# A change to a kernel

A Trainium2 kernel in Tile. Each change is traced through the code before it is run; then its result is given, and at the end why.

## The inputs

From the reference program:

~~~python
D_MODEL = 2048
BATCH = 1
SEQ = 256
DEPTH = 1
GDN_HEADS = 8
GDN_HEAD_DIM = 128
GDN_WIDTH = GDN_HEADS * GDN_HEAD_DIM
CONV_WIDTH = 4
GDN_CHUNK = 64
MOBA_HEADS = 8
MOBA_HEAD_DIM = 128
MOBA_WIDTH = MOBA_HEADS * MOBA_HEAD_DIM
MOBA_BLOCK = 256
MOBA_TOPK = 3
MOBA_QCHUNK = 128
NORM_EPS = 1e-6
NEG_INF = -1e30
SPLITS = (3 * GDN_WIDTH, GDN_WIDTH, GDN_HEADS, GDN_HEADS, 3 * MOBA_WIDTH, MOBA_WIDTH, D_MODEL, D_MODEL)
IN_WIDTH = 3 * GDN_WIDTH + GDN_WIDTH + 2 * GDN_HEADS + 3 * MOBA_WIDTH + MOBA_WIDTH + 2 * D_MODEL
kernel_name = "hybrid_gdn_moba_gated_merge"
_drawn_inputs = setup_inputs
def setup_inputs(seed: int = 0) -> dict:
    key = jax.random.key(seed)
    ks = jax.random.split(key, 12)
    f32 = jnp.float32
    x = jax.random.normal(ks[0], (BATCH, SEQ, D_MODEL), f32)
    pre_norm_w = 1.0 + 0.05 * jax.random.normal(ks[1], (DEPTH, D_MODEL), f32)
    w_in = jax.random.normal(ks[2], (DEPTH, D_MODEL, IN_WIDTH), f32) * (D_MODEL ** -0.5)
    conv_w = jax.random.normal(ks[3], (DEPTH, CONV_WIDTH, 3 * GDN_WIDTH), f32) * (CONV_WIDTH ** -0.5)
    a_log = jnp.log(jax.random.uniform(ks[4], (DEPTH, GDN_HEADS), f32, minval=1.0, maxval=16.0))
    dt = jnp.exp(jax.random.uniform(ks[5], (DEPTH, GDN_HEADS), f32, minval=np.log(1e-3), maxval=np.log(1e-1)))
    dt_bias = dt + jnp.log(-jnp.expm1(-dt))
    gdn_norm_w = 1.0 + 0.05 * jax.random.normal(ks[6], (DEPTH, GDN_HEAD_DIM), f32)
    w_branch_a = jax.random.normal(ks[7], (DEPTH, GDN_WIDTH, D_MODEL), f32) * (GDN_WIDTH ** -0.5)
    w_branch_b = jax.random.normal(ks[8], (DEPTH, MOBA_WIDTH, D_MODEL), f32) * (MOBA_WIDTH ** -0.5)
    w_out = jax.random.normal(ks[9], (DEPTH, D_MODEL, D_MODEL), f32) * (D_MODEL ** -0.5)
    post_norm_w = 1.0 + 0.05 * jax.random.normal(ks[10], (DEPTH, D_MODEL), f32)
    return {"x": x, "pre_norm_w": pre_norm_w, "w_in": w_in, "conv_w": conv_w, "a_log": a_log,
            "dt_bias": dt_bias, "gdn_norm_w": gdn_norm_w, "w_branch_a": w_branch_a,
            "w_branch_b": w_branch_b, "w_out": w_out, "post_norm_w": post_norm_w}
def setup_inputs(seed=0):
    import zlib
    import numpy as np
    out = dict(_drawn_inputs(seed))
    spreads = {}
    factors = {}
    for name, (base, spread) in spreads.items():
        noise = np.random.default_rng([zlib.crc32(name.encode()), seed]).standard_normal(out[name].shape)
        drawn = base * np.exp(spread * noise) if base else spread * noise
        out[name] = __import__('jax').numpy.asarray(drawn.astype(out[name].dtype))
    for name, factor in factors.items():
        out[name] = (out[name] * factor).astype(out[name].dtype)
    return out
~~~

## The kernel

This version passes the check below. Parts that the changes do not touch are left out, as marked.

~~~python
from contextlib import ExitStack
import concourse.bass as bass
import concourse.tile as tile
from concourse import mybir
from concourse.masks import make_identity
from concourse._compat import with_exitstack
F32 = mybir.dt.float32
F32R = mybir.dt.float32r
BF16 = mybir.dt.bfloat16
AF = mybir.ActivationFunctionType
ALU = mybir.AluOpType
AX = mybir.AxisListType
P = 128
EPS = 1e-6
NEG = -1e30
WARM = 2
WARM2 = 1
STATS = 1, 2, 4, 5
PG_WAIT = 3.5
PGT_WAIT = 0.5
D_WAIT = 7
SC_WAIT = 4
T_WAIT = (5, 4, 4, 4)
M_WAIT = 2
W_WAIT = 5
L_WAIT = 4.5
LC_WAIT = 5.5
INV = (0.6, 2)
SLOW = 8
V_WAIT = 8
SV_WAIT = 1
OS_WAIT = 3
# ... lines 33 to 36 left out
ORDER = (
    "q0 mv0 zg0 q1 kq2 kq3 zg1 v0 v1 v2 ga0 zm0 zm1 mv1 v3 mk0 mk1 mk2 mk3 ga1 ga2 ua0 ua1"
).split()
class Halves:
    def __init__(self, *halves):
        self.halves = halves
    def __getitem__(self, i):
        p, k, *rest = i
        n = self.halves[0].shape[1]
        first = k.start if isinstance(k, slice) else k
        o = first // n * n
        k = slice(k.start - o, k.stop - o) if isinstance(k, slice) else k - o
        return self.halves[first // n][(p, k, *rest)]
class Queue:
    def __init__(self):
        self.items = []
        self.wait = 0.0
    def add(self, gen):
        self.items.append(gen)
    def tick(self):
        self.wait -= 0.5
        while self.items and self.wait <= 1e-6:
            try:
                self.wait += next(self.items[0])
            except StopIteration:
                self.items.pop(0)
        if not self.items:
            self.wait = 0.0
    def drain(self):
        while self.items:
            self.tick()
# ... lines 68 to 83 left out
):
    nc = tc.nc
    B, S, D = x.shape
    NT = S // P
    KT = D // P
    H = a_log.shape[1]
    HD = gdn_norm_w.shape[1]
    GW = H * HD
    NTAP = conv_w.shape[1]
    assert B == 1 and NT == 2 and HD == P and H == 8
    xf = x.rearrange("b s d -> (b s) d")
    of = out.rearrange("b s d -> (b s) d")
# ... lines 96 to 99 left out
    CQ, CK, CV, CZ = 0, GW, 2 * GW, 3 * GW
    CMQ = 4 * GW + 2 * H
    CMK, CMV, CMZ = CMQ + GW, CMQ + 2 * GW, CMQ + 3 * GW
    CGA = CMQ + 4 * GW
    CGB = CGA + D
    cst = ctx.enter_context(tc.tile_pool(name="cst", bufs=1))
    big = ctx.enter_context(tc.tile_pool(name="big", bufs=1))
    wraw = ctx.enter_context(tc.tile_pool(name="wraw", bufs=3))
    wspl = ctx.enter_context(tc.tile_pool(name="wspl", bufs=3))
    wk = ctx.enter_context(tc.tile_pool(name="wk", bufs=2))
    dram = ctx.enter_context(tc.tile_pool(name="dram", bufs=1, space=bass.MemoryType.DRAM))
    early = ExitStack()
    wf = early.enter_context(tc.tile_pool(name="wf", bufs=8))
    acc = ctx.enter_context(tc.tile_pool(name="acc", bufs=4, space=bass.MemoryType.PSUM))
    aux = ctx.enter_context(tc.tile_pool(name="aux", bufs=4, space=bass.MemoryType.PSUM))
    def acc_tile(name):
        return acc.tile([P, 512], F32, tag="acc", name=name)
    def aux_tile(name):
        return aux.tile([P, 512], F32, tag="aux", name=name)
    gq, vq, mq = Queue(), Queue(), Queue()
    aq, bq = [Queue(), Queue()], [Queue(), Queue()]
    after = [0]
    extra = []
    held = []
    def tick():
        after[0] -= 0.5
        for q in (gq, vq, mq, *(() if held else aq + bq), *extra):
            q.tick()
    pin = tc.keep_in_program_order
    def mm(*args, **kwargs):
        return pin(nc.tensor.matmul(*args, **kwargs))
    def tr(*args):
        return pin(nc.tensor.transpose(*args))
    NCV = 3 * GW // P
    nba = 2 * H
    ZG = (0, 348, 696, GW + nba)
    ZW, ZBA = ZG[3] - ZG[2], GW - ZG[2]
    nrow = cst.tile([KT, P], F32, name="nrow")
    rawk = [big.tile([P, KT // 2, 512], F32, tag=f"g{i}", name=f"rawf_k{i}") for i in range(2)]
    ones = cst.tile([P, P], F32, name="ones")
# ... lines 140 to 149 left out
    prow = big.tile([P, P], F32, tag="ga", name="prow")
    xall = big.tile([P, NT, D], F32, tag="u1", name="x")
    xs = [xall[:, t, :] for t in range(NT)]
    for c in range(KT // 2):
        for t in range(NT):
            cs = slice(c * 256, (c + 1) * 256)
            nc.sync.dma_start(xs[t][:, cs], xf[t * P : (t + 1) * P, cs])
        for k in range(2 * c, 2 * c + 2):
            c0 = 0 if k else P
            nc.sync.dma_start(rawk[k // 8][:, k % 8, c0:], w_in[k * P : (k + 1) * P, CK + c0 : CK + 512])
    ident = cst.tile([P, P], F32, name="ident")
    make_identity(nc, ident)
    rstd = cst.tile([P, NT], F32, name="rstd")
    epst = cst.tile([P, 1], F32, name="epst")
    nc.vector.memset(epst, EPS)
    pin(nc.scalar.copy(rstd, epst.to_broadcast([P, NT])))
    nc.vector.memset(prow, 0.0)
    nc.sync.dma_start(prow[0 : NTAP * NCV, :], conv_w.rearrange("o t (m p) -> (o t m) p", p=P))
    nc.sync.dma_start(prow[NTAP * NCV : NTAP * NCV + 1, :], gdn_norm_w)
    adrow = cst.tile([1, nba], F32, name="adrow")
    nc.sync.dma_start(adrow[:, :H], a_log)
    nc.sync.dma_start(adrow[:, H:], dt_bias)
    mask_t = cst.tile([P, P], F32, name="mask_t")
    nc.gpsimd.memset(mask_t, 0.0)
    nc.gpsimd.affine_select(
        out=mask_t, in_=mask_t, compare_op=ALU.is_ge, fill=NEG, base=0, pattern=[[1, P]], channel_multiplier=-1
    )
    tri_u = cst.tile([P, P], F32, name="tri_u")
    nc.gpsimd.memset(tri_u, 1.0)
    nc.gpsimd.affine_select(
        out=tri_u, in_=tri_u, compare_op=ALU.is_ge, fill=0.0, base=0, pattern=[[1, P]], channel_multiplier=-1
    )
    mask_m = cst.tile([P, 2 * P], F32, name="mask_m")
    nc.gpsimd.memset(mask_m, 0.0)
    nc.gpsimd.affine_select(
        out=mask_m[:, P:],
        in_=mask_m[:, P:],
        compare_op=ALU.is_ge,
        fill=NEG,
        base=0,
        pattern=[[-1, P]],
        channel_multiplier=1,
    )
    xps = [cst.tile([P, NTAP - 1 + S], F32, name=f"xp_{i}") for i in range(3)]
    for xp in xps:
        nc.gpsimd.memset(xp[:, 0 : NTAP - 1], 0.0)
    xpi = [0]
    splits, fourth = [0], []
    def split(raw, shape, name):
        splits[0] += 1
        pool = fourth[0] if fourth and splits[0] % 4 == 0 else wspl
        hi = pool.tile(shape, F32R, tag="hi", name=f"hi_{name}")
        lo = pool.tile(shape, F32R, tag="lo", name=f"lo_{name}")
        nc.scalar.copy(hi, raw)
        nc.vector.tensor_tensor(lo, raw, hi.bitcast(F32), op=ALU.subtract)
        return hi, lo
    ncol = cst.tile([P, KT], F32, name="ncol")
    hT = Halves(*(big.tile([P, KT // 2, 2 * S], F32R, tag=f"hT{i}", name=f"hT_{i}") for i in range(2)))
    ssx = cst.tile([P, NT, 4], F32, name="ssx")
    def turn(c):
        pts = [aux_tile(f"hTp_{c}_{i}") for i in range(1 if c else 2)]
        pts = [pts[0][:, :S], pts[-1][:, S:]]
        for k in range(2):
            for t in range(NT):
                f = (2 * c + k) * P
                tr(pts[k][:, t * P : (t + 1) * P], xs[t][:, f : f + P], ident)
        return pts
    def turned(c, pt):
        hi = wspl.tile([P, 2, 512], F32R, tag="hi", name=f"hi_k0_{c}")
        lo = wspl.tile([P, 2, 512], F32R, tag="lo", name=f"lo_k0_{c}")
        for i in range(2):
# ... lines 221 to 237 left out
            )
            parts.append((hi[:, i], lo[:, i]))
    def stats(c):
        cs = slice(c * 512, (c + 1) * 512)
        for t in range(NT):
            j0 = wk.tile([P, 512], BF16, tag="jy", name=f"jx_{c}_{t}")
            if t == 0:
                pin(nc.scalar.activation(j0, xs[t][:, cs], AF.Square, accum_out=ssx[:, t, c : c + 1]))
            else:
                pin(
                    nc.vector.scalar_tensor_tensor(
                        j0, xs[t][:, cs], 1.0, xs[t][:, cs], op0=ALU.mult, op1=ALU.mult, accum_out=ssx[:, t, c : c + 1]
                    )
                )
    nrstd = cst.tile([P, NT], F32, name="nrstd")
    qscale = cst.tile([P, NT], F32, name="qscale")
    dgs = [wf.tile([P, P], F32, tag="f256", name=f"dg_{t}") for t in range(NT)]
    def root():
        pin(nc.scalar.activation(rstd, rstd, AF.Sqrt, bias=epst, scale=1.0 / D))
    def factors():
        pin(nc.vector.reciprocal(rstd, rstd))
        pin(nc.vector.tensor_scalar_mul(nrstd, rstd, -1.0))
        pin(nc.vector.tensor_scalar_mul(qscale, rstd, float(HD) ** -0.5))
        for t in range(NT):
            pin(nc.vector.tensor_scalar_mul(dgs[t], ident, rstd[:, t : t + 1]))
    parts = []
    def first_products(k, part):
        for m in range(4):
            ms, pt = slice(m * P, (m + 1) * P), pfirst[m]
            if (k, m) == (0, 0):
                if part == 0:
                    (h, l), x = (p[:, ms] for p in parts[0]), hT[:, 0, :]
                    mm(pt[:, :S], h, x[:, :S], start=False, stop=False)
                    mm(pt[:, :S], l, x[:, :S], start=False, stop=False)
                    mm(pt[:, S:], h, x[:, S:], start=False, stop=False)
            elif part == 0:
                mm(pt, parts[k][0][:, ms], hT[:, k, :], start=(k == 0), stop=False)
            else:
                mm(pt[:, :S], parts[k][1][:, ms], hT[:, k, :S], start=False, stop=(k == KT - 1))
    pnc = aux_tile("pnc")
    tr(pnc[:, :KT], nrow, ident[:KT, :KT])
    pin(nc.vector.tensor_copy(ncol, pnc[:, :KT]))
    pt = turn(0)
    for i in range(WARM2):
        mm(warm[:, :P], ones, ones, start=True, stop=True)
    turned(0, pt)
    for c in range(KT // 2):
        for i, part in ((0, 0), (0, 1), (1, 0), (1, 1)):
            if (i, part) == ((1, 0), (0, 1), (0, 0), (0, 1))[min(c, 3)] and 2 * c + 2 < KT:
                if c < 3 or c % 2:
                    pts = [turn(c + 1 + j) for j in range(1 if c < 3 else 2)]
                if c == STATS[-1] + 1:
                    factors()
                turned(c + 1, pts.pop(0))
                if c == STATS[-1]:
                    root()
            if (i, part) == (0, c < 2) and c in STATS:
                stats(STATS.index(c))
                if c == STATS[-1]:
                    pin(nc.vector.tensor_reduce(rstd, ssx, axis=AX.X, op=ALU.add))
            first_products(2 * c + i, part)
    rrow = cst.tile([P, S], F32, name="rrow")
    prr = aux_tile("prr")
    for t in range(NT):
        mm(prr[:, t * P : (t + 1) * P], ones, dgs[t], start=True, stop=True)
    nc.vector.tensor_copy(rrow, prr[:, :S])
    pcol = cst.tile([P, P], F32, name="pcol")
    pcp = aux_tile("pcp")
    tr(pcp[:, :P], prow, ident)
    mm(pcp[:, P : P + nba], ones[0:1, :], adrow, start=True, stop=True)
    nc.vector.tensor_copy(pcol, pcp[:, :P])
    nad = cst.tile([P, nba], F32, name="nad")
    nc.vector.tensor_copy(nad, pcp[:, P : P + nba])
    na, dtb = nad[:, :H], nad[:, H:]
    def proj_t(col, name):
        pts = [acc_tile(f"a_{name}_{m}") for m in range(2)]
        for kb in range(2):
            raw = wraw.tile([P, 8, 256], F32, tag="raw", name=f"raw_{name}_{kb}")
            nc.sync.dma_start(
                raw, w_in[kb * 1024 : (kb + 1) * 1024, col : col + 256].rearrange("(k p) c -> p k c", p=P)
            )
            for m in range(2):
                hi, lo = split(raw[:, :, m * P : (m + 1) * P], [P, 8, P], f"{name}_{kb}_{m}")
                for kk in range(8):
                    k = kb * 8 + kk
                    mm(pts[m], hi[:, kk, :], hT[:, k, :], start=(k == 0), stop=False)
                    mm(pts[m][:, :S], lo[:, kk, :], hT[:, k, :S], start=False, stop=(k == KT - 1))
                    if kk % 4 == 3:
                        tick()
        return pts
    def proj_n(w, col, stat, nk, name, width=512, bank=acc_tile):
        pts = [bank(f"a_{name}_{t}")[:, :width] for t in range(NT)]
        for kb in range(nk // 4):
            raw = wraw.tile([P, 4, width], F32, tag="raw", name=f"raw_{name}_{kb}")
            nc.sync.dma_start(raw, w[kb * 512 : (kb + 1) * 512, col : col + width].rearrange("(k p) c -> p k c", p=P))
            for u in range(2):
                hi, lo = split(raw[:, 2 * u : 2 * u + 2, :], [P, 2, width], f"{name}_{kb}_{u}")
                for kk in range(2):
                    k = kb * 4 + u * 2 + kk
                    for t in range(NT):
                        sh = stat[:, k, t * P : (t + 1) * P]
                        sl = stat[:, k, S + t * P : S + (t + 1) * P]
                        mm(pts[t], sh, hi[:, kk, :], start=(k == 0), stop=False)
                        mm(pts[t], sh, lo[:, kk, :], start=False, stop=False)
                        mm(pts[t], sl, hi[:, kk, :], start=False, stop=(k == nk - 1))
                    tick()
        return pts
    beta = cst.tile([P, NT, H], F32, name="beta")
    gcol = cst.tile([P, NT, H], F32, name="gcol")
    gx = cst.tile([P, H], F32, name="gx")
    dec = big.tile([P, H, 3 * P], F32, tag="u1", name="dec")
    late = []
    decaying = [True]
    def decays():
        pbt = [pt[:, ZBA:ZW] for pt in pzg]
        zz = cst.tile([P, NT, H], F32, name="zz")
        sp = cst.tile([P, NT, H], F32, name="sp")
        for t in range(NT):
            pa_ = pbt[t][:, H:]
            pin(nc.vector.scalar_tensor_tensor(zz[:, t, :], pa_, rstd[:, t : t + 1], dtb, op0=ALU.mult, op1=ALU.add))
        for t in range(NT):
            pb_ = pbt[t][:, :H]
            pin(nc.scalar.activation(beta[:, t, :], pb_, AF.Exp, scale=nrstd[:, t : t + 1]))
        pin(nc.scalar.activation(sp, zz, AF.Abs))
        pin(nc.scalar.activation(sp, sp, AF.Exp, scale=-1.0))
        pin(nc.scalar.activation(na, na, AF.Exp))
        pin(nc.scalar.activation(sp, sp, AF.Ln, bias=ones[:, 0:1]))
        pin(nc.vector.scalar_tensor_tensor(sp, zz, 0.0, sp, op0=ALU.max, op1=ALU.add))
        pin(
            nc.vector.scalar_tensor_tensor(
                sp, sp, -1.0, na.unsqueeze(1).to_broadcast([P, NT, H]), op0=ALU.mult, op1=ALU.mult
            )
        )
        nc.vector.tensor_scalar_add(beta, beta, 1.0)
        nc.vector.reciprocal(beta, beta)
        yield 0.5
        for f in late:
            f()
        yield PG_WAIT
        pg = aux_tile("pg")
        mm(pg[:, 0:nba], tri_u, sp, start=True, stop=True)
        mm(pg[:, nba : nba + H], ones, sp[:, 0, :], start=True, stop=True)
        nc.vector.tensor_copy(gcol, pg[:, 0:nba].rearrange("p (t h) -> p t h", t=NT))
        nc.vector.tensor_tensor(gx, pg[:, nba : nba + H], gcol[:, 0, :], op=ALU.subtract)
        yield PGT_WAIT
        pgt = aux_tile("pgt")
        tr(pgt[0:nba, :P], gcol.rearrange("p t h -> p (t h)"), ident)
        grs = cst.tile([nba, P], F32, name="grs")
        nc.vector.tensor_copy(grs, pgt[0:nba, :P])
        g_d = dram.tile([nba, P], F32, name="g_d")
        nc.gpsimd.dma_start(g_d, grs)
        grow = big.tile([P, NT, H, P], F32, tag="z0", name="grow")
        nc.gpsimd.dma_start(
            grow.rearrange("p t h n -> p (t h n)"),
            g_d.rearrange("a n -> (a n)").unsqueeze(0).broadcast_to([P, nba * P]),
        )
        yield D_WAIT
        for h in range(0, H, 2):
            for h_ in (h, h + 1):
                for t in range(NT):
                    pin(
                        nc.vector.scalar_tensor_tensor(
                            dec[:, h_, 2 * t * P : (2 * t + 1) * P],
                            grow[:, t, h_, :],
                            gcol[:, t, h_ : h_ + 1],
                            mask_t,
                            op0=ALU.subtract,
                            op1=ALU.add,
                        )
                    )
            nc.vector.tensor_tensor(
                dec[:, h : h + 2, P : 2 * P],
                grow[:, 1, h : h + 2, :],
                gx[:, h : h + 2].unsqueeze(2).to_broadcast([P, 2, P]),
                op=ALU.add,
            )
            yield 1
        for h in range(0, H, 2):
            pin(nc.scalar.activation(dec[:, h : h + 2, :], dec[:, h : h + 2, :], AF.Exp))
            if h + 2 < H:
                yield 1
        decaying.pop()
    def halves(pt, name):
        y = wf.tile([P, S], F32, tag="f256", name=f"y_{name}")
        nc.scalar.copy(y, pt[:, S:])
        nc.vector.tensor_tensor(y, pt[:, :S], y, op=ALU.add)
        return y
    def conv_silu(y, m, late=None):
        xp = xps[xpi[0] % 3]
        xpi[0] += 1
        nc.vector.tensor_tensor(xp[:, NTAP - 1 :], y, rrow, op=ALU.mult)
        nc.scalar.activation(y, xp[:, 0:S], AF.Copy, scale=pcol[:, m : m + 1])
        for j in range(1, NTAP):
            nc.vector.scalar_tensor_tensor(
                y, xp[:, j : j + S], pcol[:, j * NCV + m : j * NCV + m + 1], y, op0=ALU.mult, op1=ALU.add
            )
        if late is None:
            nc.scalar.activation(y, y, AF.Silu)
        else:
            late.append(lambda: pin(nc.scalar.activation(y, y, AF.Silu)))
    HG = H // 2
    gsl, gvt = [], []
    for g in range(2):
        gt = big.tile([P, HG * 6 * P + NT * HG * P], F32, tag=f"g{g}", name=f"gdn_{g}")
        gsl.append(gt[:, : HG * 6 * P].rearrange("p (h n) -> p h n", h=HG))
        gvt.append(gt[:, HG * 6 * P :].rearrange("p (t h e) -> p t h e", t=NT, h=HG))
    def sl(h):
        return gsl[h // HG][:, h % HG, :]
    def vt(t, h):
        return gvt[h // HG][:, t, h % HG, :]
    nrm = cst.tile([P, 2, NT, H], F32, name="nrm")
    ssk, ssq = nrm[:, 0], nrm[:, 1]
    cj = cst.tile([P, NT, H], F32, name="cj")
    sk = cst.tile([P, NT, H], F32, name="sk")
    ssoo = cst.tile([P, NT, H], F32, name="ssoo")
    fo = cst.tile([P, NT, H], F32, name="fo")
    l_d = dram.tile([4, H, 64, 64], F32, name="l_d")
    t_d = dram.tile([4, H, 64, 64], F32, name="t_d")
    sc_left = [H]
    def score_pair(h, kT, qT):
        kqs = []
        for m in range(2):
            kq = big.tile([P, 2, 2 * S], F32R, tag=("tt", "tw")[m], name=f"kq_{h + m}")
            for i, y in enumerate((kT[m], qT[m])):
                nc.scalar.copy(kq[:, i, :S], y)
                nc.vector.tensor_tensor(kq[:, i, S:], y, kq[:, i, :S].bitcast(F32), op=ALU.subtract)
            kqs.append(kq)
        yield SC_WAIT
        pq = aux_tile(f"qt_{h}")
        for m in range(2):
            for t in range(NT):
                i = 2 * m + t
                tr(pq[:, i * P : (i + 1) * P], qT[m][:, t * P : (t + 1) * P], ident)
        for m in range(2):
            for t in range(NT):
                i = 2 * m + t
                jq = wk.tile([P, P], BF16, tag="jq", name=f"jq_{h + m}_{t}")
                nc.scalar.activation(
                    jq, pq[:, i * P : (i + 1) * P], AF.Square, accum_out=ssq[:, t, h + m : h + m + 1]
                )
            yield from scores(h + m, kqs[m])
        for b in range(4):
            t, p_ = b // 2, b % 2
            c0 = t * 4 * P + p_ * 64
            nc.gpsimd.dma_start(
                l_d[b, h : h + 2].rearrange("h j i -> j h i"),
                gsl[h // HG][p_ * 64 : p_ * 64 + 64, h % HG : h % HG + 2, c0 : c0 + 64],
            )
    def scores(h, kq):
        p1 = aux_tile(f"s1_{h}")
        p2 = aux_tile(f"s2_{h}")
        for t, pt in enumerate((p1.rearrange("p (a n) -> p a n", a=2), p2[:, :S].rearrange("p (a n) -> p a n", a=2))):
            for i, (a, b) in enumerate(((0, 0), (0, S), (S, 0))):
                mm(pt, kq[:, 0, a + t * P : a + (t + 1) * P], kq[:, :, b + t * P : b + S], start=(i == 0), stop=(i == 2))
        yield 0.5
        jk = wk.tile([P, P], BF16, tag="jk", name=f"jk_{h}")
        nc.vector.scalar_tensor_tensor(
            jk, p1[:, :P], 1.0, ident, op0=ALU.mult, op1=ALU.mult, accum_out=ssk[:, 0, h : h + 1]
        )
        nc.vector.scalar_tensor_tensor(
            jk, p2[:, :P], 1.0, ident, op0=ALU.mult, op1=ALU.mult, accum_out=ssk[:, 1, h : h + 1]
        )
        c_ = cj[:, :, h : h + 1]
        nc.vector.tensor_scalar_add(c_, ssk[:, :, h : h + 1], EPS)
        nc.vector.reciprocal(c_, c_)
        nc.vector.tensor_tensor(c_, c_, beta[:, :, h : h + 1], op=ALU.mult)
        nc.vector.scalar_tensor_tensor(
            sl(h)[:, 0 : 4 * P].rearrange("p (a n) -> p a n", a=2),
            p1.rearrange("p (a n) -> p a n", a=2),
            cj[:, 0, h : h + 1],
            dec[:, h, 0 : 2 * P].unsqueeze(1).to_broadcast([P, 2, 2 * P]),
            op0=ALU.mult,
            op1=ALU.mult,
        )
        nc.vector.scalar_tensor_tensor(
            sl(h)[:, 4 * P :].rearrange("p (a n) -> p a n", a=2),
            p2[:, : 2 * P].rearrange("p (a n) -> p a n", a=2),
            cj[:, 1, h : h + 1],
            dec[:, h, 2 * P :].unsqueeze(1).to_broadcast([P, 2, P]),
            op0=ALU.mult,
            op1=ALU.mult,
        )
        sc_left[0] -= 1
        if not sc_left[0]:
            nc.scalar.activation(sk, ssk, AF.Sqrt, bias=epst)
        yield 1
    def lazily(make):
        made = []
        def get():
            if not made:
                made.append(make())
            return made[0]
        return get
    def zm_tile():
        assert not decaying
        return big.tile([P, NT, GW], F32, tag="z0", name="zm")
    z_tiles = {
        "zg": lazily(lambda: big.tile([P, NT, GW], F32, tag="z2", name="zg")),
        "zm": lazily(zm_tile),
    }
    zg, zm = z_tiles["zg"], z_tiles["zm"]
    def silu_out(n, c0, c1, pts):
        for t in range(NT):
            pin(
                nc.scalar.activation(
                    z_tiles[n]()[:, t, c0:c1], pts[t][:, : c1 - c0], AF.Silu, scale=rstd[:, t : t + 1]
                )
            )
    def silu_gate(n, c):
        c0, c1 = (ZG[c], ZG[c + 1]) if n == "zg" else (c * 512, (c + 1) * 512)
        silu_out(n, c0, c1, proj_n(w_in, {"zg": CZ, "zm": CMZ}[n] + c0, hT, KT, f"{n}{c}", c1 - c0))
    kTs = [[] for _ in range(H // 2)]
    def keys(p):
        pk = proj_t(CK + 2 * p * P, f"k{2 * p}")
        kTs[p] += [halves(pk[m], f"k{2 * p + m}") for m in range(2)]
        for m in range(2):
            conv_silu(kTs[p][m], H + 2 * p + m)
    def queries(p):
        h = 2 * p
        pq = proj_t(CQ + h * P, f"q{h}")
        qTs = [halves(pq[m], f"q{h + m}") for m in range(2)]
        for m in range(2):
            conv_silu(qTs[m], h + m)
        gq.add(score_pair(h, kTs[p], qTs))
        if p == H // 2 - 1:
            gq.add(inverse())
            gq.add(solve())
    inv = []
    def inverse():
        lc = big.tile([P, 64, 64], F32, tag="u1", name="lc")
        tv = big.tile([P, 16, 64], F32, tag="tv", name="tv")
        tw = big.tile([P, 16, 64], F32, tag="tw", name="tw")
        nc.gpsimd.memset(tv, 1.0)
        for g in range(4):
            nc.gpsimd.affine_select(
                out=tv[32 * g : 32 * g + 32],
                in_=tv[32 * g : 32 * g + 32],
                compare_op=ALU.is_equal,
                fill=0.0,
                base=g,
                pattern=[[4, 16], [-1, 64]],
                channel_multiplier=0,
            )
        rows = [slice(16 * r, 16 * r + 16) for r in range(4)]
        yield 0.5
        for js in rows:
            nc.gpsimd.dma_start(lc[0:32, js], l_d.rearrange("b h j i -> (b h) j i")[:, js])
        def copy(r, g):
            pin(nc.scalar.copy(lc[32 * g : 32 * g + 32, rows[r]], lc[0:32, rows[r]]))
        yield LC_WAIT
        for g in range(1, 4):
            copy(0, g)
        for j in range(63):
            if j < 48 and j % 16 in (4, 7, 10):
                copy(j // 16 + 1, (j % 16 - 1) // 3)
            n, r = j // 4 + 1, 63 - j
            pin(
                nc.vector.tensor_tensor(
                    tw[:, :n, :r],
                    lc[:, j : j + 1, j + 1 :].to_broadcast([P, n, r]),
                    tv[:, :n, j : j + 1].to_broadcast([P, n, r]),
                    op=ALU.mult,
                )
            )
            pin(nc.vector.tensor_tensor(tv[:, :n, j + 1 :], tv[:, :n, j + 1 :], tw[:, :n, :r], op=ALU.subtract))
            yield INV[after[0] > 0]
        for g in range(4):
            nc.gpsimd.dma_start(
                t_d.rearrange("b h (c g) i -> g (b h) c i", g=4)[g], tv[32 * g : 32 * g + 32]
            )
        for t, tag in enumerate(("tt", "tw")):
            tl = big.tile([P, H, P], F32, tag=tag, name=f"inv_{t}")
            inv.append(tl)
            nc.gpsimd.memset(tl[64:P, :, 0:64], 0.0)
            for p_ in range(2):
                ps = slice(p_ * 64, p_ * 64 + 64)
                nc.gpsimd.dma_start(tl[ps, :, ps], t_d[2 * t + p_].rearrange("h c i -> c h i"))
        yield L_WAIT
        lo_, hi_ = slice(0, 64), slice(64, 128)
        tmp = big.tile([P, NT, H, 64], F32, tag="tv", name="tmp")
        def blocks(name):
            pts = [aux_tile(f"{name}_{t}") for t in range(NT)]
            return [pt.rearrange("p (h c) -> p h c", h=H) for pt in pts]
        pb = blocks("tl")
        for t in range(NT):
            for h in range(H):
                tr(pb[t][lo_, h, :], inv[t][lo_, h, 0:64], ident[lo_, lo_])
            nc.scalar.copy(tmp[lo_, t], pb[t][lo_])
        yield SV_WAIT
        pb = blocks("ltl")
        for t in range(NT):
            for h in range(H):
                mm(pb[t][hi_, h, :], sl(h)[lo_, t * 4 * P + 64 : t * 4 * P + 128], tmp[lo_, t, h], start=True, stop=True)
            nc.scalar.copy(tmp[hi_, t], pb[t][hi_])
        yield SV_WAIT
        pb = blocks("tlt")
        for t in range(NT):
            for h in range(H):
                mm(pb[t][lo_, h, :], tmp[hi_, t, h], inv[t][hi_, h, 64:128], start=True, stop=True)
            nc.vector.tensor_scalar_mul(inv[t][lo_, :, 64:128], pb[t][lo_], -1.0)
        yield SV_WAIT
    def v_tok(h, vTs):
        yield V_WAIT
        while sc_left[0]:
            yield 1
        pv = aux_tile(f"vt_{h}")
        for t in range(NT):
            for m in range(2):
                i = 2 * t + m
                tr(pv[:, i * P : (i + 1) * P], vTs[m][:, t * P : (t + 1) * P], ident)
        nc.vector.tensor_tensor(
            gvt[h // HG][:, :, h % HG : h % HG + 2, :],
            pv.rearrange("p (t m e) -> p t m e", t=NT, m=2),
            sk[:, :, h : h + 2].unsqueeze(3).to_broadcast([P, NT, 2, P]),
            op=ALU.mult,
        )
    v_left = [H // 2]
    def values(p):
        h = 2 * p
        pv_ = proj_t(CV + h * P, f"v{h}")
        vTs = [halves(pv_[m], f"v{h + m}") for m in range(2)]
        for m in range(2):
            conv_silu(vTs[m], 2 * H + h + m)
        vq.add(v_tok(h, vTs))
        v_left[0] -= 1
        after[0] = SLOW
    ga_ = big.tile([P, D // 512, NT, 512], F32, tag="ga", name="ga")
    def ga(c, t):
        return ga_[:, c, t, :]
    def free_tile(shape, dtype, tag, name):
        gq.drain()
        return big.tile(shape, dtype, tag=tag, name=name)
    gb_tile = lazily(lambda: free_tile([P, D // 512, NT, 512], F32, "g1", "gb"))
    obs = []
    def ob_tile():
        while not obs:
            gq.tick()
        return obs[0]
    def gate_place(n, c, t):
        return ga(c, t) if n == "ga" else gb_tile()[:, c, t, :]
    def sigmoid_gate(n, col, c):
        pts = proj_n(w_in, col + c * 512, hT, KT, f"{n}{c}")
        for t in range(NT):
            nc.scalar.activation(gate_place(n, c, t), pts[t], AF.Sigmoid, scale=rstd[:, t : t + 1])
# ... lines 682 to 684 left out
    sq = Queue()
    extra.append(sq)
    def block(w, c, h, x):
        return w[h * 512 : (h + 1) * 512, (c + x) * 512 : (c + x + 1) * 512].rearrange("(k p) c -> p k c", p=P)
    def fetch(tq, w, c, order):
        for i in order:
            nc.gpsimd.dma_start(tq[i], block(w, c, *((0, 0), (1, 1), (0, 1))[i]))
    def weight_sums(tq, w, c, wait):
        yield wait
        for o, a in ((0, 2), (1, 0)):
            for u in range(2):
                us = slice(2 * u, 2 * u + 2)
                pin(nc.vector.tensor_tensor(tq[o][:, us], tq[o][:, us], tq[a][:, us], op=ALU.add))
                yield 1
            if o == 0:
                nc.gpsimd.dma_start(tq[2], block(w, c, 1, 1), accum_op=ALU.add)
        formed.append(True)
    def prepare(tq, w, c, order):
        fetch(tq, w, c, order)
        formed.clear()
        sq.add(weight_sums(tq, w, c, T_WAIT[len(tqs)]))
        tqs.append(tq)
    def product(a, raw, banks, first, name):
        for u in range(2):
            hi, lo = split(raw[:, 2 * u : 2 * u + 2, :], [P, 2, 512], f"{name}_{u}")
            for kk in range(2):
                k = 2 * u + kk
                for (ah, al), pt, new in zip(a, banks, first):
                    mm(pt, ah[:, k], hi[:, kk, :], start=(new and k == 0), stop=False, skip_group_check=True)
                    mm(pt, ah[:, k], lo[:, kk, :], start=False, stop=False, skip_group_check=True)
                    mm(pt, al[:, k], hi[:, kk, :], start=False, stop=(k == 3), skip_group_check=True)
                tick()
    def quarters(x):
        def quarter(t, h):
            ks = slice(4 * h, 4 * h + 4)
            return x[:, ks, t * P : (t + 1) * P], x[:, ks, S + t * P : S + (t + 1) * P]
        return quarter
    def load(w, h, c, name):
        raw = wraw.tile([P, 4, 512], F32, tag="raw", name=f"raw_{name}{c}_{h}")
        nc.sync.dma_start(raw, w[h * 512 : (h + 1) * 512, c * 512 : (c + 1) * 512].rearrange("(k p) c -> p k c", p=P))
        return raw
    def seven(quarter, s_, tq, w, c, banks, name, fill=lambda i: None, done=lambda b: None):
        c11, c12, c21, c22 = banks
        s5 = tq[0][:, 0]
        product([quarter(0, 0)], load(w, 0, c, name), [c21], [True], f"{name}p1")
        fill(0)
        while not (formed and s_):
            for q in (dq, sq, iq, wq, mq):
# ... lines 733 to 736 left out
        dq.add(steps(lambda: nc.scalar.copy(s5, c12), lambda: nc.vector.tensor_tensor(c12, s5, c21, op=ALU.subtract)))
        nc.gpsimd.dma_start(tq[1], block(w, c, 1, 0), accum_op=ALU.add)
        fill(1)
        dq.drain()
        product([quarter(0, 1)], load(w, 1, c, name), [c11], [False], f"{name}p2")
        product([s_[2]], tq[2], [c21], [False], f"{name}p7")
        dq.add(steps(lambda: nc.vector.tensor_tensor(c22, s5, c21, op=ALU.subtract), lambda: done(c11)))
        fill(2)
        product([s_[3]], load(w, 1, c + 1, name), [c12], [False], f"{name}p3")
        dq.drain()
        dq.add(steps(lambda: done(c12), lambda: done(c22)))
        fill(3)
        product([quarter(1, 1)], tq[1], [c21], [False], f"{name}p4")
        dq.add(later(lambda: done(c21)))
    dq = Queue()
    extra.append(dq)
    def steps(*fs):
        for f in fs:
            yield 0.5
            f()
    def later(f):
        yield 1
        f()
    def branch_pair(i):
# ... lines 761 to 764 left out
        if not fourth:
# ... lines 766 to 768 left out
            fourth.append(ctx.enter_context(tc.tile_pool(name="wx", bufs=1)))
        c11, c12, c21, c22 = (acc_tile(f"a_ua{c}_{n}") for n in ("11", "12", "21", "22"))
        place = {id(c11): (c, 0), id(c12): (c + 1, 0), id(c21): (c, 1), id(c22): (c + 1, 1)}
        def done(b):
            cc, t = place[id(b)]
            nc.vector.tensor_tensor(ga(cc, t), ga(cc, t), b, op=ALU.mult)
        gate = gate_beside(*(("ga", 3, CGA), ("gb", 0, CGB))[i])
        def beside(j):
            if j == 3:
                if i == 0:
                    z = [z_tile(k, "ua2") for k in range(3)]
                    prepare(z, wa, 2, (0, 1, 2))
                else:
                    gb23 = gb_tile()[:, 2:4].rearrange("p c t n -> p (c t) n")
                    prepare((gb23, z_tile(0, "ub"), z_tile(2, "ub")), wb, 0, (0, 2, 1))
            gate(j)
        seven(quarters(oaT[0]), oas, tqs[-1], wa, c, (c11, c12, c21, c22), f"ua{c}", fill=beside, done=done)
        if i == 1:
            iq.add(input_sums())
    def gate_beside(n, g, col):
        quarter = quarters(hT)
        pts = [aux_tile(f"a_{n}{g}_{t}") for t in range(NT)]
        def gate(h):
            raw = load(w_in[:, col : col + D], h, g, n)
            product([quarter(0, h), quarter(1, h)], raw, pts, [h == 0] * 2, f"{n}{g}_{h}")
            if h == 3:
                for t in range(NT):
                    nc.scalar.activation(gate_place(n, g, t), pts[t], AF.Sigmoid, scale=rstd[:, t : t + 1])
        return gate
    def z_tile(i, name):
        return big.tile([P, 4, 512], F32, tag=f"z{i}", name=f"tq_{name}_{i}")
    iq = Queue()
    extra.append(iq)
    ob_sums = []
    def sum_tiles(name):
        tls = [big.tile([P, 2, 4, P], F32R, tag=tg, name=f"{name}_{tg}") for tg in ("tt", "tw", "tv")]
        last = [wk.tile([P, 4, P], F32R, tag="s", name=f"{name}4_{p}") for p in ("hi", "lo")]
        return [tl[:, 0] for tl in tls] + last[:1], [tl[:, 1] for tl in tls] + last[1:]
    def input_sums():
        hi, lo = sum_tiles("obs")
        l = big.tile([P, 4, 4, P], F32, tag="z1", name="obs_f")
        l = [l[:, i] for i in range(4)]
        quarter = quarters(obs[0])
        def whole(o, t, h):
            a, b = (x.bitcast(F32) for x in quarter(t, h))
            nc.vector.tensor_tensor(l[o], a, b, op=ALU.add)
        def less(o, a, b):
            nc.vector.tensor_tensor(l[o], l[a], l[b], op=ALU.subtract)
        def part(i):
            nc.scalar.copy(hi[i], l[i])
            nc.vector.tensor_tensor(lo[i], l[i], hi[i].bitcast(F32), op=ALU.subtract)
# ... lines 820 to 839 left out
    def solve():
        oT = big.tile([P, H, 2 * S], F32R, tag="u1", name="oaT")
        oaT[0] = oT
        def step(t, which):
            for g in range(2):
                ps = aux_tile(f"sv_{t}_{which}_{g}")
                p3 = ps.rearrange("p (h e) -> p h e", e=P)
                for hh in range(4):
                    h = g * 4 + hh
                    o_ = slice(hh * P, (hh + 1) * P)
                    w = inv[t][:, h, :] if which == 0 else sl(h)[:, P : 2 * P]
                    mm(ps[:, o_], w, vt(0 if which else t, h), start=True, stop=True)
# ... lines 852 to 855 left out
        def normed(t, oz):
            pso = [aux_tile(f"so_{t}_{g}") for g in range(2)]
            for g, ps in enumerate(pso):
                for hh in range(4):
                    h = g * 4 + hh
                    o_ = slice(hh * P, (hh + 1) * P)
                    if t == 0:
                        mm(ps[:, o_], sl(h)[:, 2 * P : 3 * P], vt(0, h), start=True, stop=True)
# ... lines 864 to 866 left out
            for g, ps in enumerate(pso):
                for hh in range(4):
                    h = g * 4 + hh
                    jq = wk.tile([P, P], BF16, tag="jq", name=f"jo_{t}_{h}")
# ... lines 871 to 895 left out
        def halved(hi, lo, p3):
            nc.scalar.activation(hi, p3, AF.Copy, scale=gn)
            nc.vector.scalar_tensor_tensor(lo, p3, gn, hi.bitcast(F32), op0=ALU.mult, op1=ALU.subtract)
        def turned_outputs(ozs):
# ... lines 900 to 906 left out
            for t in (1, 0):
                for g in range(2):
                    ks = slice(4 * g, 4 * g + 4)
                    halved(oT[:, ks, t * P : (t + 1) * P], oT[:, ks, S + t * P : S + (t + 1) * P], a[t, g])
                yield 1
            oa_f = big.tile([P, 2, 4, P], F32, tag="tv", name="oa_f")
# ... lines 913 to 923 left out
            for i, o, tag in ((0, (1, 1), "tt"), (1, (0, 0), "tw"), (3, (0, 1), None), (2, (1, 0), "tv")):
                if tag:
                    tl = big.tile([P, 2, 4, P], F32R, tag=tag, name=f"oas_{i}")
                    sums[i] = tl[:, 0], tl[:, 1]
                else:
                    sums[i] = [wk.tile([P, 4, P], F32R, tag="s", name=f"oas_{i}_{n}") for n in ("hi", "lo")]
# ... lines 930 to 937 left out
        ozs = [big.tile([P, 2, HG, P], F32, tag=tg, name=f"oz_{t}") for t, tg in enumerate(("tv", "tw"))]
        for t in range(NT):
            yield from normed(t, ozs[t])
        obs.append(big.tile([P, H, 2 * S], F32R, tag="g0", name="obT"))
        tg = big.tile([P, 2, 4, 512], F32, tag="g1", name="tq_g")
        tz = big.tile([P, 4, 512], F32, tag="z2", name="tq_z")
# ... lines 944 to 946 left out
        while attended[0] < H:
            yield 0.5
        held.append(True)
        yield from turned_outputs(ozs)
        held.pop()
    mv = big.tile([P, NT, GW], F32, tag="z1", name="mv")
    def attention_values(c):
        pts = proj_n(w_in, CMV + c * 512, hT, KT, f"mv{c}")
        for t in range(NT):
            nc.scalar.activation(mv[:, t, c * 512 : (c + 1) * 512], pts[t], AF.Copy, scale=rstd[:, t : t + 1])
    attended = [0]
    def attend(h, qT, kT):
# ... lines 959 to 962 left out
        s = wk.tile([P, 3 * P], F32, tag="s", name=f"s_{h}")
        mx = wk.tile([P, 2], F32, tag="mx", name=f"mx_{h}")
        sm = wk.tile([P, 2], F32, tag="sm", name=f"sm_{h}")
        nc.vector.scalar_tensor_tensor(s[:, 0:P], ps[:, 0:P], qscale[:, 0:1], mask_m[:, P:], op0=ALU.mult, op1=ALU.add)
        nc.vector.scalar_tensor_tensor(s[:, P:], ps[:, P : 3 * P], qscale[:, 1:2], mask_m, op0=ALU.mult, op1=ALU.add)
        nc.vector.tensor_reduce(mx[:, 0:1], s[:, 0:P], axis=AX.X, op=ALU.max, negate=True)
        nc.vector.tensor_reduce(mx[:, 1:2], s[:, P:], axis=AX.X, op=ALU.max, negate=True)
        nc.scalar.activation(s[:, 0:P], s[:, 0:P], AF.Exp, bias=mx[:, 0:1], accum_out=sm[:, 0:1])
        nc.scalar.activation(s[:, P:], s[:, P:], AF.Exp, bias=mx[:, 1:2], accum_out=sm[:, 1:2])
        nc.vector.reciprocal(sm, sm)
        yield A_WAIT2
# ... lines 974 to 976 left out
        pT = wk.tile([P, 3 * P], F32, tag="pT", name=f"pT_{h}")
# ... lines 978 to 980 left out
        po = aux_tile(f"po_{h}")
        hc = slice(h * P, (h + 1) * P)
        mm(po[:, 0:P], pT[:, 0:P], mv[:, 0, hc], start=True, stop=True)
        mm(po[:, P : 2 * P], pT[:, P : 2 * P], mv[:, 0, hc], start=True, stop=False)
# ... lines 985 to 989 left out
    def turned_attention(h):
        yield A_WAIT4
        while not obs:
            yield 0.5
        pt = aux_tile(f"pt_{h}")
        for t in range(NT):
            tr(pt[:, t * P : (t + 1) * P], zm()[:, t, h * P : (h + 1) * P], ident)
        obT = obs[0]
        nc.scalar.copy(obT[:, h, :S], pt[:, :S])
        nc.vector.tensor_tensor(obT[:, h, S:], pt[:, :S], obT[:, h, :S].bitcast(F32), op=ALU.subtract)
        yield 0.5
    def attention(p):
        h = 2 * p
        pq = proj_t(CMQ + h * P, f"mq{h}")
        qTs = [halves(pq[m], f"mq{h + m}") for m in range(2)]
        pk = proj_t(CMK + h * P, f"mk{h}")
        kTs = [halves(pk[m], f"mk{h + m}") for m in range(2)]
        for m in range(2):
            nc.vector.tensor_tensor(kTs[m], kTs[m], rrow, op=ALU.mult)
        for m in range(2):
            aq[m].add(attend(h + m, qTs[m], kTs[m]))
    merged = []
    wq = Queue()
    extra.append(wq)
    def weighted(c, pb, wait=1):
        yield wait
        for t in range(NT):
            nc.vector.tensor_tensor(gb_tile()[:, c, t, :], gb_tile()[:, c, t, :], pb[t], op=ALU.mult)
            yield 0.5
        for t in range(NT):
            nc.vector.tensor_tensor(ga(c, t), ga(c, t), gb_tile()[:, c, t, :], op=ALU.add)
            yield 0.5
        merged.append(c)
    def branch(c):
        wq.add(weighted(c, proj_n(wb, c * 512, ob_tile(), H, f"ub{c}"), W_WAIT))
    for m in range(4):
        kTs[m // 2].append(halves(pfirst[m], f"k{m}"))
    pzg = proj_n(w_in, CZ + ZG[2], hT, KT, "zg2", ZW, aux_tile)
    late.append(lambda: silu_out("zg", ZG[2], GW, pzg))
    gq.add(decays())
    for m in range(4):
# ... lines 1031 to 1050 left out
    def ready(cond):
        while not cond():
            for q in (dq, sq, iq, wq, mq):
                q.tick()
# ... lines 1055 to 1057 left out
    def weighted_half(b):
        i = next(i for i in range(4) if bb[i] is b)
        c, t = i % 2, i // 2
        nc.vector.tensor_tensor(gb_tile()[:, c, t, :], gb_tile()[:, c, t, :], b, op=ALU.mult)
        nc.vector.tensor_tensor(ga(c, t), ga(c, t), gb_tile()[:, c, t, :], op=ALU.add)
        ready_halves.append(c)
        if ready_halves.count(c) == 2:
            merged.append(c)
    ob = quarters(ob_tile())
    seven(ob, ob_sums, tqs[-1], wb, 0, bb, "ub", fill=gate_beside("gb", 2, CGB), done=weighted_half)
    prepare([z_tile(i, "y") for i in (1, 0, 2)], wo, 0, (0, 2, 1))
    mT = [big.tile([P, KT // 2, 2 * S], F32R, tag="u1", name="mT_0")]
    SH, SL = sum_tiles("sum")
    def freed(i):
        return gb_tile()[:, i // 2, i % 2, :]
    sf = [freed(i).rearrange("p (k n) -> p k n", n=P) for i in range(4)]
    y_sums, turned_blocks = [], []
    def merge(c):
# ... lines 1076 to 1079 left out
        for t in range(NT):
            pt = aux_tile(f"mt_{c}_{t}")
            for q in range(4):
                tr(pt[:, q * P : (q + 1) * P], ga(c, t)[:, q * P : (q + 1) * P], ident)
            p3s.append(pt.rearrange("p (k n) -> p k n", n=P))
        for t, p3 in enumerate(p3s):
            ks = slice(4 * (c % 2), 4 * (c % 2) + 4)
            hi = mT[c // 2][:, ks, t * P : (t + 1) * P]
            lo = mT[c // 2][:, ks, S + t * P : S + (t + 1) * P]
# ... lines 1089 to 1092 left out
            yield 0.5
        turned_blocks.append(c)
        if c == 1:
            nc.vector.tensor_tensor(sf[2], sf[1], p3s[1], op=ALU.subtract)
# ... lines 1097 to 1111 left out
    root = wk.tile([P, 1], F32, tag="rstd", name="root")
# ... lines 1113 to 1115 left out
    mT.append(big.tile([P, KT // 2, 2 * S], F32R, tag="hT0", name="mT_1"))
# ... lines 1117 to 1120 left out
    def beside_first(i):
        if i < 2:
            product([ob(0, i), ob(1, i)], load(wb, i, 3, "ub"), pb, [i == 0] * 2, f"ub3_{i}")
        if i == 1:
            wq.add(weighted(3, pb))
            mq.add(merge(3))
            spare = big.tile([P, 2, 4, 512], F32, tag="hT1", name="tq_y2")
            ga01 = ga_[:, 0:2].rearrange("p c t n -> p (c t) n")
            tq_next.extend((spare[:, 0], ga01, spare[:, 1]))
            fetch(tq_next, wo, 2, (0, 2, 1))
    tq_next = []
    seven(first_half, y_sums, tqs[-1], wo, 0, banks, "y", fill=beside_first)
    postw = big.tile([P, D], F32, tag="z2", name="postw")
    nc.gpsimd.dma_start(postw, post_norm_w.broadcast_to([P, D]))
    yw = [big.tile([P, D], F32, tag=f"z{1 - t}", name=f"yw_{t}") for t in range(NT)]
    ssy = [cst.tile([P, 4], F32, name=f"ssy_{t}") for t in range(NT)]
    def weigh(c, t, pt, i=None, c0=0, width=512):
        jy = wk.tile([P, 512], BF16, tag="jy", name=f"jy_{c}_{t}_{c0}")[:, :width]
        cs = slice(c * 512 + c0, c * 512 + c0 + width)
        i = c if i is None else i
        pin(nc.scalar.activation(jy, pt, AF.Square, accum_out=ssy[t][:, i : i + 1]))
        pin(nc.vector.tensor_tensor(yw[t][:, cs], pt, postw[:, cs], op=ALU.mult))
    def so_far(t, first=None):
        rb = wk.tile([P, 2], F32, tag="mx", name=f"rb_{t}_{first is None}")[:, 0:1]
        if first is None:
            pin(nc.vector.tensor_reduce(rb, ssy[t][:, 0:3], axis=AX.X, op=ALU.add))
            pin(nc.vector.tensor_scalar(rb, rb, 1.0 / D, EPS, op0=ALU.mult, op1=ALU.add))
        else:
            pin(nc.vector.scalar_tensor_tensor(rb, ssy[t][:, 0:1], 1.0 / D, first, op0=ALU.mult, op1=ALU.add))
        return rb
    def finish(t, rb):
        rs = wk.tile([P, 1], F32, tag="rstd", name=f"rs_{t}")
# ... lines 1153 to 1155 left out
        for i, (c0, c1) in enumerate(((0, 128), (128, 640), (640, 1216), (1216, 1792), (1792, D))):
            cs = slice(c0, c1)
            pin(
                nc.vector.scalar_tensor_tensor(
# ... lines 1160 to 1162 left out
            if t == 1 or i in (2, 4):
                cs = slice(begin, c1)
                begin = c1
                (nc.scalar if t == 1 and i % 2 else nc.sync).dma_start(of[t * P : (t + 1) * P, cs], yw[t][:, cs])
    def rest(c, h, pts):
        product([second_half(t, h) for t in range(NT)], load(wo, 2 + h, c, "y"), pts, [False, False], f"y{c}_{h}")
    parts = []
    def last_parts(kb):
        raw = load(wo, kb, 3, "y")
        tl = big.tile([P, 2, 2, 2, 512], F32R, tag=("g0", "hT1")[kb - 2], name=f"keep_{kb}")
        for u in range(2):
            hi, lo = tl[:, u, 0], tl[:, u, 1]
            pin(nc.scalar.copy(hi, raw[:, 2 * u : 2 * u + 2, :]))
            pin(nc.vector.tensor_tensor(lo, raw[:, 2 * u : 2 * u + 2, :], hi.bitcast(F32), op=ALU.subtract))
            parts.append((hi, lo))
    ready(lambda: 3 in turned_blocks)
    formed.clear()
# ... lines 1180 to 1182 left out
    def beside_second(i):
        if i == 0:
            rest(0, 1, (banks[0], banks[2]))
        elif i < 3:
            rest(1, i - 1, (banks[1], banks[3]))
        else:
            last_parts(2)
        if i == 1:
            for t in range(NT):
                weigh(0, t, banks[2 * t])
    rest(0, 0, (banks[0], banks[2]))
    seven(first_half, y_sums, tq_next, wo, 2, (c11, c12, c21, c22), "y", fill=beside_second)
    hx = big.tile([P, NT, D], F32, tag="u1", name="hx")
    for t in range(NT):
# ... lines 1197 to 1205 left out
    def last(t, pt, c0, width):
        for k in range(8):
            hi, lo = (x[:, k % 2, c0 : c0 + width] for x in parts[k // 2])
            sh, sl_ = (x[:, k % 4] for x in second_half(t, k // 4))
            mm(pt, sh, hi, start=False, stop=False, skip_group_check=True)
            mm(pt, sh, lo, start=False, stop=False, skip_group_check=True)
            mm(pt, sl_, hi, start=False, stop=(k == 7), skip_group_check=True)
# ... lines 1213 to 1223 left out
_INS = ["x", "pre_norm_w", "w_in", "conv_w", "a_log", "dt_bias", "gdn_norm_w", "w_branch_a", "w_branch_b", "w_out", "post_norm_w"]
_OUTS = [((1, 256, 2048), "float32")]
def kernel(**inputs):
# ... lines 1227 to 1233 left out
    for name in _INS:
        a = _np.ascontiguousarray(inputs[name])
        arrays[f"in_{name}_dram"] = a
        args.append(nc.dram_tensor(f"in_{name}_dram", a.shape, _mybir.dt.from_np(a.dtype), kind="ExternalInput").ap())
    for i, (shape, dtype) in enumerate(_OUTS):
        dt = _mybir.dt.from_np(_np.dtype(dtype))
        args.append(nc.dram_tensor(f"out_{i}_dram", shape, dt, kind="ExternalOutput").ap())
# ... lines 1241 to 1246 left out
~~~

## The check

Each version is built for the chip and then run in the instruction-level simulator with its race detector on. The run must end, and the outputs must be finite and agree with the reference within bounds. A version can fail by a data race, a semaphore race, a deadlock, NaN or inf, wrong values, a read of memory that it has not written, or a refusal by the build. The simulator fills memory that was never written with NaN and refuses most reads of bytes that still belong to an earlier tile. Tile gives a tile its slot at its first write; tiles of one tag take their slots in the order in which the code first writes them, while other ready work may be reordered; a deadlock over slots is found when the kernel is built.

## Change 1, to the kernel above

~~~diff
--- before.py
+++ after.py
@@ -348,6 +348,7 @@
     dec = big.tile([P, H, 3 * P], F32, tag="u1", name="dec")
     late = []
     decaying = [True]
+    identity = []
     def decays():
         pbt = [pt[:, ZBA:ZW] for pt in pzg]
         zz = cst.tile([P, NT, H], F32, name="zz")
@@ -412,6 +413,20 @@
                 op=ALU.add,
             )
             yield 1
+        one = wk.tile([P, 2], F32, tag="mx", name="one")
+        pin(nc.vector.memset(one, 1.0))
+        identity.append(big.tile([P, 16, 64], F32, tag="tv", name="tv"))
+        for g in range(4):
+            gp = slice(32 * g, 32 * g + 32)
+            nc.gpsimd.affine_select(
+                out=identity[0][gp],
+                in_=one[gp, 0:1].unsqueeze(2).to_broadcast([32, 16, 64]),
+                compare_op=ALU.is_equal,
+                fill=0.0,
+                base=g,
+                pattern=[[4, 16], [-1, 64]],
+                channel_multiplier=0,
+            )
         for h in range(0, H, 2):
             pin(nc.scalar.activation(dec[:, h : h + 2, :], dec[:, h : h + 2, :], AF.Exp))
             if h + 2 < H:
@@ -565,19 +580,8 @@
     inv = []
     def inverse():
         lc = big.tile([P, 64, 64], F32, tag="u1", name="lc")
-        tv = big.tile([P, 16, 64], F32, tag="tv", name="tv")
+        (tv,) = identity
         tw = big.tile([P, 16, 64], F32, tag="tw", name="tw")
-        nc.gpsimd.memset(tv, 1.0)
-        for g in range(4):
-            nc.gpsimd.affine_select(
-                out=tv[32 * g : 32 * g + 32],
-                in_=tv[32 * g : 32 * g + 32],
-                compare_op=ALU.is_equal,
-                fill=0.0,
-                base=g,
-                pattern=[[4, 16], [-1, 64]],
-                channel_multiplier=0,
-            )
         rows = [slice(16 * r, 16 * r + 16) for r in range(4)]
         yield 0.5
         for js in rows:
~~~

### Trace

1. The diff, in order.
 - Hunk 1 adds an empty Python list `identity` beside `decaying`.
 - Hunk 2, in `decays`: a new `one`, [P, 2] F32, pool `wk`, tag "mx" (2 slots); a pinned VectorE memset; a `big` tile [P, 16, 64] F32, tag "tv" (1 slot), appended to `identity`; four GpSimd `affine_select` calls, 32 partitions each, reading a broadcast of `one` and writing the tile.
 - Hunk 3, in `inverse`: the `big.tile` call for `tv`, its memset and its four in-place selects go; `(tv,) = identity` takes the tile.
 - No PSUM bank or explicit semaphore is touched.

2. Names. `identity` is bound before `def decays()`. Is the list filled when `inverse` unpacks it? `gq.add(decays())` precedes the printed ORDER work. `queries(p)` adds `score_pair`, and at p == 3 also `inverse()`. `Queue.tick` only advances `items[0]` and pops it at StopIteration, so `decays` runs to `decaying.pop()` before `inverse` starts. The append stands outside every loop, giving exactly one element, and the one-name unpack succeeds.

3. Values. Formerly `tv` was 1.0 everywhere, then kept where g + 4c - i == 0 and filled with 0.0 elsewhere. Now the input is `one[gp, 0:1]`, also 1.0.
 - g=0: slice 0:32, c=0 keeps i=0, c=15 keeps i=60.
 - g=1: slice 32:64, c=0 keeps i=1.
 - g=3: slice 96:128, c=15 keeps i=63.
 The four outputs cover all 128 partitions and all 1024 columns. The select writes both kept and filled elements, so a prior memset of the tile is unnecessary. The result matches the old identity.

4. Operand shape. `one[gp, 0:1]` is [32, 1]; `.unsqueeze(2)` makes [32, 1, 1]; the broadcast makes [32, 16, 64], steps 0 on free dimensions. Size-1 dimensions in the middle are already broadcast in `lc[:, j : j + 1, j + 1 :].to_broadcast([P, n, r])`, and `gx[...]` uses `unsqueeze(2)`. Is the access legal for GpSimd? It is SBUF to SBUF, F32, with dim 0 stepping one row as the Trainium skill's SBUF page requires of operand partitions; later zero steps stay in that row. Input and output start in the same partition. The Trainium skill does not say anything specific about a repeated source for `affine_select`; a source read repeatedly has no write overlap, and out is dense.

5. Tag "tv". Could an earlier holder block the new first write? Printed users are `tmp`, `sum_tiles`, `oa_f`, `oas_2` and `oz_0`, all after the inverse loop starts. `score_pair` takes "tt" and "tw", not "tv". So the slot is free in `decays`, and the tile merely holds it longer, through the score pairs. The next tile, `tmp`, is first written after the t_d stores are emitted, as before. The tag's largest size is unchanged, so no space grows.

6. Tag "mx". Users are `mx_h` in `attend`, `one`, and later `rb`. Size is the same, [P, 2]. Can `one` join a cycle? Its memset and four readers are emitted with no yield between. In `attend`, `mx` is written by two reduces and last read in print by the two Exp activations before `yield A_WAIT2`; partly omitted `attend` lines after that yield are not guessed at. `attend` work is added only at mk0 and later, while `decays` is queued before ORDER begins. If some `mx_h` came first, its readers precede the pinned memset in program order and depend on nothing from it. On account of `one`, a later `mx_h` waits at most for the four selects, whose own needs are the memset and the free "tv" slot.

7. Neighbours. On VectorE the pinned memset follows the `dec` additions and precedes no waiting partner. On GpSimd the selects follow the `grow` DMA issue; that DMA needs g_d's store, already needed by the `dec` writes. Waiting for `one` behind those writes delays GpSimd but closes no loop: those writes need only `grow`, `gcol` and `gx`, and the score stores come later.

8. Ordering of bytes. The memset to the selects is VectorE to GpSimd, tracked as a tile dependency. The GPSIMD page warns that consecutive Pool instructions are no barrier across cores; each select reads only `one` and writes its own 32 partitions, so none reads another's output. The first reader of `tv` is the multiply at j=0, n=1, r=63, reading `tv[:, :1, 0:1]`; then the subtraction updates `tv[:, :1, 1:]`. At j=31, n=8; at j=62, n=16, r=1. Every such read lies in the filled tile, and Tile inserts the cross-engine wait on the selects. The removed memset had only the removed selects and these readers behind it.

9. `tw` in `inverse` still follows the `kq` tile of that tag, and the `lc` claim on "u1" still waits for `dec` readers. Moving `tv` earlier adds no claim on either. `decaying.pop()` still follows the Exp loop, and no yield was added, so tick accounting is unchanged.

10. Weighing: no fault found. The riskiest new access is the GpSimd read through `one[gp, 0:1].unsqueeze(2).to_broadcast([32, 16, 64])`; `pin(nc.vector.memset(one, 1.0))` closes its initialisation, and the slot order of "tv" closes its target. The forecast is a pass, with small remaining doubt over omitted users of the two tags and the broadcast input on this instruction.

Verdict before the run: it passes the check (chance of passing: 92 in 100).

### Result

The version passed the check. It also gave the right result on a Trainium2 chip.

## Why change 1 passed

A near version deadlocked:

~~~text
DeadlockException: Deadlock detected!
Tile tq_y2_6178 (needed by I-6179, InstDMACopy from kernel.py::691) is waiting for a slot of tag 'hT1' of pool 'big' (bufs=1); all of that tag's slots are held by hT_1_167.
Tile tq_z_4079 (needed by I-4081, InstDMACopy from kernel.py::691) is waiting for a slot of tag 'z2' of pool 'big' (bufs=1); all of that tag's slots are held by zg_681.
Tile tq_ua2_1_4904 (needed by I-4907, InstDMACopy from kernel.py::691) is waiting for a slot of tag 'z1' of pool 'big' (bufs=1); all of that tag's slots are held by mv_480.
[cut]
~~~

From that version to this one:

~~~diff
--- before.py
+++ after.py
@@ -349,4 +349,5 @@
     late = []
     decaying = [True]
+    identity = []
     def decays():
         pbt = [pt[:, ZBA:ZW] for pt in pzg]
@@ -413,5 +414,18 @@
             )
             yield 1
-        pin(nc.vector.memset(tw[:, 0, 0:1], 1.0))
+        one = wk.tile([P, 2], F32, tag="mx", name="one")
+        pin(nc.vector.memset(one, 1.0))
+        identity.append(big.tile([P, 16, 64], F32, tag="tv", name="tv"))
+        for g in range(4):
+            gp = slice(32 * g, 32 * g + 32)
+            nc.gpsimd.affine_select(
+                out=identity[0][gp],
+                in_=one[gp, 0:1].unsqueeze(2).to_broadcast([32, 16, 64]),
+                compare_op=ALU.is_equal,
+                fill=0.0,
+                base=g,
+                pattern=[[4, 16], [-1, 64]],
+                channel_multiplier=0,
+            )
         for h in range(0, H, 2):
             pin(nc.scalar.activation(dec[:, h : h + 2, :], dec[:, h : h + 2, :], AF.Exp))
@@ -565,18 +579,8 @@
             gq.add(solve())
     inv = []
-    tv = big.tile([P, 16, 64], F32, tag="tv", name="tv")
-    tw = big.tile([P, 16, 64], F32, tag="tw", name="tw")
     def inverse():
         lc = big.tile([P, 64, 64], F32, tag="u1", name="lc")
-        for g in range(4):
-            nc.gpsimd.affine_select(
-                out=tv[32 * g : 32 * g + 32],
-                in_=tw[32 * g : 32 * g + 32, 0:1, 0:1].to_broadcast([32, 16, 64]),
-                compare_op=ALU.is_equal,
-                fill=0.0,
-                base=g,
-                pattern=[[4, 16], [-1, 64]],
-                channel_multiplier=0,
-            )
+        (tv,) = identity
+        tw = big.tile([P, 16, 64], F32, tag="tw", name="tw")
         rows = [slice(16 * r, 16 * r + 16) for r in range(4)]
         yield 0.5
~~~

The delicate place is slot order on the one-slot `big` tags that the score tiles share with the inverse. `score_pair` puts its `kq` tiles in `("tt", "tw")[m]`, and `gq` runs `decays`, then every `score_pair`, then `inverse`. Here `tw` is created inside `inverse` and first written by the multiply at j = 0, after the last `kq`. The early constant sits in `one`, a `wk` tile of tag "mx" with 2 slots, whose four readers follow at once. The early tile takes "tv", which no printed code claims before the inverse.

The near version wrote `pin(nc.vector.memset(tw[:, 0, 0:1], 1.0))` in `decays`. Since a tile takes its slot at its first write, that `tw` held tag "tw" before the first `kq`, while its last readers lay in `inverse`. The scores need that slot, and `inverse` loads `l_d`, which the scores store, so the wait closes on itself. The printed part of the message names only `tq_y2`, `tq_z` and `tq_ua2_1`, blocked behind `hT_1`, `zg` and `mv`. These are likely downstream of the stalled scores; the pair on "tw" is not among the printed lines. The slot rule comes from the task's statement of Tile, the cycle from the code. The build gave no program for the near version; this version passed in the simulator and on a chip.

The trace in hindsight. The forecast was right. One clause of step 7 is too narrow: the `dec` writes need more than `grow`, `gcol` and `gx`, since they also read `mask_t` and wait for the "u1" slot that `xall` held; neither depends on the new selects, so its conclusion stands. Steps 5 and 9 decided it: 5 shows that "tv" has no printed user in the score phase, while `score_pair` takes "tt" and "tw"; 9 keeps `tw` behind the `kq` tile of its tag, though in one clause, without following the cycle an earlier write of `tw` would cause. Recounted: j = 31 gives n = 8, j = 62 gives n = 16 and r = 1, and g = 3, c = 15 keeps i = 63. The pass settles that the builder accepts the broadcast source of `affine_select`, left open in step 4, and that the omitted users of "tv" and "mx" close no cycle. Step 6 left the omitted part of `attend` unjudged.

To carry over. When initialisation of a tile moves earlier in a queue of generators, list every tile that shares its one-slot tag between the new first write and the last read; one whose result that last read needs closes a deadlock, even if the early write covers a single column.
